# A change to a kernel

A Trainium2 kernel in Tile. Each change is traced through the code before it is run; then its result is given, and at the end why.

## The inputs

From the reference program:

~~~python
D_MODEL = 1024
BATCH = 1
SEQ = 256
DEPTH = 2
HEAD_DIM = 64
GROUP_HEADS = 4
GROUP_WIDTH = GROUP_HEADS * HEAD_DIM
N_GROUPS = 4
D_MIX = N_GROUPS * GROUP_WIDTH
NSA_HEADS = GROUP_HEADS
GDN_HEADS = GROUP_HEADS
MLSTM_HEADS = GROUP_HEADS
CMP_STRIDE = 16
CMP_BLOCK = 2 * CMP_STRIDE
CMP_HIDDEN = 256
SLC_BLOCK = 64
N_SLC = 16
N_LOCAL_SLC = 2
WINDOW = 512
Q_BLOCK = 128
FORCE = 1e6
N_BUCKETS = 32
MAX_DISTANCE = 128
SC_WIDTH = 3
GDN_CONV = 4
GDN_CHUNK = 64
MLSTM_CHUNK = 64
D_FF = 2816
N_SUBLAYERS = 3
EPS = 1e-6
D_IN = sum(s for _, s in IN_LAYOUT)
kernel_name = "hymba_style_nsa_conv_gdn_mlstm_macaron"
~~~

The reference program's inputs, by name, type and shape:

~~~text
x: float32 [1, 256, 1024]
c: float32 [1, 1024]
ada_w: float32 [2, 1024, 9216]
ada_b: float32 [2, 9216]
norm_g: float32 [2, 3, 1024]
ffn1_w13: float32 [2, 1024, 5632]
ffn1_w2: float32 [2, 2816, 1024]
ffn2_w13: float32 [2, 1024, 5632]
ffn2_w2: float32 [2, 2816, 1024]
w_in: float32 [2, 1024, 3484]
b_in: float32 [2, 3484]
q_norm_g: float32 [2, 64]
k_norm_g: float32 [2, 64]
cmp_pos: float32 [2, 32, 64]
cmp_k_w1: float32 [2, 2048, 256]
cmp_k_w2: float32 [2, 256, 64]
cmp_v_w1: float32 [2, 2048, 256]
cmp_v_w2: float32 [2, 256, 64]
t5_table: float32 [32, 4]
sc_conv_w: float32 [2, 3, 256]
gdn_conv_w: float32 [2, 4, 768]
gdn_A_log: float32 [2, 4]
gdn_dt_bias: float32 [2, 4]
gdn_norm_g: float32 [2, 64]
mlstm_f_bias: float32 [2, 4]
mlstm_norm_g: float32 [2, 64]
mix_norm_g: float32 [2, 2, 256]
w_out: float32 [2, 1024, 1024]
~~~

## The kernel

This version passes the check below. Parts that the changes do not touch are left out, as marked.

~~~python
import math
from contextlib import ExitStack
import numpy as np
import concourse.bass as bass
import concourse.tile as tile
from concourse import mybir
from concourse._compat import with_exitstack
F32 = mybir.dt.float32
F32R = mybir.dt.float32r
AF = mybir.ActivationFunctionType
ALU = mybir.AluOpType
I32 = mybir.dt.int32
# ... lines 13 to 15 left out
D = 1024
T = 256
# ... lines 18 to 20 left out
KD = D // 128
# ... lines 22 to 37 left out
FEAT = [("k0", _half("c_k", 0)), ("k1", _half("c_k", 1)), ("q0", _half("c_q", 0)), ("q1", _half("c_q", 1)),
        ("v0", _half("c_v", 0)), ("v1", _half("c_v", 1)), ("z0", _half("c_z", 0)), ("z1", _half("c_z", 1)),
        ("dq0", _half("d_q", 0)), ("dq1", _half("d_q", 1)), ("dk0", _half("d_k", 0)), ("dk1", _half("d_k", 1)),
        ("o0", _half("d_o", 0)), ("o1", _half("d_o", 1)), ("aq0", _half("a_q", 0)), ("aq1", _half("a_q", 1)),
        ("ksw", np.concatenate([COLS["a_k_slc"], COLS["a_k_win"]])),
        ("kvc", np.concatenate([COLS["a_k_cmp"], COLS["a_v_cmp"]])),
        ("c0", _half("b_c", 0)), ("c1", _half("b_c", 1)), ("x0", _half("b_x", 0)), ("x1", _half("b_x", 1)),
        ("b0", _half("b_b", 0)), ("b1", _half("b_b", 1))]
FIDX = {n: i for i, (n, _) in enumerate(FEAT)}
# ... lines 47 to 59 left out
ADA_ORDER = []
# ... lines 61 to 100 left out
def _layout(i):
# ... lines 102 to 105 left out
    a["xT"] = np.ascontiguousarray(f["x"][0].T.reshape(KD, 128, T).transpose(1, 0, 2))
    a["cb"] = np.ascontiguousarray(np.broadcast_to(f["c"].reshape(1, D), (128, D)))
    aw = f["ada_w"].transpose(0, 2, 1).reshape(L, 3, 3, 8, 128, D)
    order = np.array(ADA_ORDER)
    aw = aw[:, order[:, 0], order[:, 1], order[:, 2]]
    a["adaw"] = np.ascontiguousarray(aw)
    for n in ("ffn1", "ffn2"):
        w = np.empty((L, NF, 3, 128, 8, 128), np.float32)
        for l in range(L):
            for h in range(2):
                w[l, :, h] = f[n + "_w13"][l][:, h * FF:(h + 1) * FF].reshape(KD, 128, NF, 128).transpose(2, 1, 0, 3)
            w[l, :, 2] = f[n + "_w2"][l].reshape(NF, 128, 8, 128)
        a[n] = w.reshape(L, NF, 3, 128, 1024)
    wi = f["w_in"].reshape(L, KD, 128, -1).transpose(0, 2, 1, 3)
    a["winf"] = np.stack([wi[:, :, :, c].reshape(L, 128, 1024) for _, c in FEAT], 1)
# ... lines 121 to 125 left out
    par = np.zeros((128, L, NPL), np.float32)
# ... lines 127 to 131 left out
    for l in range(L):
        put(l, "norm", f["norm_g"][l].reshape(24, 128).T)
        put(l, "ada", f["ada_b"][l].reshape(3, 3, 8, 128)[order[:, 0], order[:, 1], order[:, 2]].T)
        put(l, "bin", np.stack([f["b_in"][l][c] for _, c in FEAT], 1))
# ... lines 136 to 156 left out
def trunk(ctx: ExitStack, tc: tile.TileContext, a: dict, out: bass.AP, dbg=None):
    nc = tc.nc
    sync = nc.sync
    class InOrder:
# ... lines 161 to 164 left out
        def __getattr__(self, name):
            f = getattr(self.engine, name)
            def call(*args, **kw):
                r = f(*args, **kw)
                if self.on and name != "dma_start":
                    if self.last is not None:
                        order(r, self.last)
# ... lines 172 to 175 left out
    const = ctx.enter_context(tc.tile_pool(name="const", bufs=1))
    wk = ctx.enter_context(tc.tile_pool(name="wk", bufs=1))
    pp = ctx.enter_context(tc.tile_pool(name="pp", bufs=1, space=PSUM))
    dp = ctx.enter_context(tc.tile_pool(name="dp", bufs=1, space=DRAM))
    BUFS = {"tc": 8, "tp": 8, "td": 4, "ta": 5, "tk": 2, "ty": 4, "smc": 12, "sma5": 1, "smd": 12, "sma": 10, "raw": 4,
            "wh": 3, "wl": 3, "bg": 3, "bx": 3, "gp": 2, "th": 5}
    PBUFS = {"ab": 2, "c": 3, "y": 3}
    def mm(o, lhsT, rhs, start=True, stop=True):
        return pe.matmul(o, lhsT, rhs, start=start, stop=stop, skip_group_check=True)
    tr = pe.transpose
    def P(name, tag):
        return pp.tile([128, 512], F32, tag=tag, bufs=PBUFS[tag], name=name)
    def TT(name, tag, dtype=F32):
        return wk.tile([128, 512], dtype, tag=tag, bufs=BUFS[tag], name=name)
    def SM(shape, name, tag, dtype=F32):
        return wk.tile(shape, dtype, tag=tag, bufs=BUFS[tag], name=name)
    def BG(name, tag="bg"):
        return wk.tile([128, 1024], F32, tag=tag, bufs=BUFS[tag], name=name)
    def split_into(hi, lo, x, eng=dve):
        act.copy(hi, x)
        eng.tensor_tensor(lo, x, hi.bitcast(F32), op=ALU.subtract)
        return hi, lo
    def split(x, shape, name, tags, eng=dve):
        hi = wk.tile(shape, F32R, tag=tags[0], bufs=BUFS[tags[0]], name=name + "h")
        lo = wk.tile(shape, F32R, tag=tags[1], bufs=BUFS[tags[1]], name=name + "l")
        return split_into(hi, lo, x, eng)
    def split_y(x, name):
        t = wk.tile([128, 2, 512], F32R, tag="ty", bufs=BUFS["ty"], name=name)
        return split_into(t[:, 0], t[:, 1], x)
    unit_no = [0]
    def raw_unit(src, n, name, tag="raw"):
        r = BG(name, tag)[:, :n]
        sync.dma_start(r, src)
        return r
    def unit(src, n, name, wide=False, eng=dve, tag="raw"):
        i = unit_no[0] = unit_no[0] + 1
        r = raw_unit(src, n, name, tag)
        return split(r, [128, n], name, ("bg", "bx") if wide and i % 2 else ("wh", "wl"), eng)
    def mm3(o, a_, b_, ca, cb, start, stop):
        mm(o, a_[0][ca], b_[0][cb], start=start, stop=False)
        mm(o, a_[0][ca], b_[1][cb], start=False, stop=False)
        mm(o, a_[1][ca], b_[0][cb], start=False, stop=stop)
    def ROW(name, dtype=F32):
        return wk.tile([4, T], dtype, tag="th", bufs=BUFS["th"], name=name)
    def F(name, tag):
        return wk.tile([128, T], F32, tag=tag, bufs=BUFS[tag], name=name)
    def order(inst, after):
        tc.add_manual_dep(inst.ins, after.ins.name,
                          mybir.DependencyInfo(mybir.DependencyClass.NoSync, mybir.DependencyReason.DATA),
                          reason="issue order")
    def dump(n, t):
        if dbg is not None and n in dbg:
            sync.dma_start(dbg[n], t)
    xT = const.tile([128, KD, T], F32, name="xT")
    hH = const.tile([128, KD, T], F32R, name="hH")
    hL = const.tile([128, KD, T], F32R, name="hL")
    hT = (hH, hL)
# ... lines 233 to 245 left out
    def load_par(l, after=None):
        PAR[l] = wk.tile([128, NPL - NP0], F32, tag="par", bufs=1, name=f"par{l}")
        if after is not None:
            order(dve.memset(PAR[l][:, 0:1], 0.0), after)
# ... lines 250 to 286 left out
    def ada_load(q, tag):
        if ada_next[0] < 72 * L:
            l, i = divmod(ada_next[0], 72)
            ada_next[0] += 1
            w = BG(f"aw{l}_{i}", tag)
            q.dma_start(w, a["adaw"][l, i])
            ada_ahead.append((w, l, i))
    def ada_use(after=None, each=False):
        if not ada_ahead:
            return
        w, l, i = ada_ahead.pop(0)
        r = dve.scalar_tensor_tensor(w, w, 1.0, cond, op0=ALU.mult, op1=ALU.mult, accum_out=mod[:, l, i:i + 1])
        if after is not None:
            order(r, after)
        norm["ada"] = r
        s, r = divmod(i, 24)
        if each:
            k, j = r // 2, 24 * s + r
            if r % 2:
                act.activation(modS[:, l, s, k:k + 1], mod[:, l, j:j + 1], AF.Identity, bias=PA(l, "ada")[:, j:j + 1])
            else:
                act.activation(modA[:, l, s, k:k + 1], mod[:, l, j:j + 1], AF.Identity, bias=biasA[:, k:k + 1],
                               scale=PA(l, "norm")[:, 8 * s + k:8 * s + k + 1])
        elif r in (15, 23):
            ada_finish(l, s, r == 23)
    def ada_step(n=1, after=None, q=pool, each=False, tag="ty"):
        for _ in range(n):
            ada_load(q, tag)
            ada_use(after, each)
# ... lines 316 to 323 left out
    def late_loads(after):
        load_par(0, after)
        order(dve.memset(cst[:, 128:129], 0.0), after)
# ... lines 327 to 330 left out
        for i in range(2):
            oh.append(TT(f"oh{i}", "tc")[:33])
            order(pool.memset(oh[i][:, 0:1], 0.0), after)
            pool.dma_start(oh[i], a["onehot"][:, 512 * i:512 * i + 512])
    def late_table(after):
        act.copy(cstR, cst[:, 0:384])
        dve.tensor_copy(Vb[:, :, 64], C("blk"))
        for i in range(2):
# ... lines 339 to 341 left out
            act.copy(s[:4], p[:4])
# ... lines 343 to 345 left out
        for g in range(2):
            cf.append(TT(f"cf{g}", "tc")[:15].rearrange("p (h t) -> p h t", h=2))
            pool.dma_start(cf[g], bass.AP(tensor=tab.tensor, offset=tab.offset + 224 + 1024 * g, ap=[[2032, 15], [512, 2], [1, T]]))
            pool.dma_start(BT[:, 2 * g:2 * g + 2], bass.AP(tensor=tabr.tensor, offset=tabr.offset + 127 + 1024 * g, ap=[[2047, 128], [512, 2], [1, T]]))
    def late_bias(after):
# ... lines 351 to 360 left out
    def par_consts(after):
        for l in range(L):
            order(dve.tensor_copy(nA[:, l], PA(l, "alog")), after)
# ... lines 364 to 366 left out
    def rsq(x, name, tag):
        shape = list(x.shape)
        y, t, p = (SM(shape, f"{name}_{c}", tag) for c in "ytp")
# ... lines 370 to 399 left out
    def summed(k):
        pool.tensor_tensor(norm["sq"][0], norm["sq"][0], norm["sq"].pop(k), op=ALU.add)
    hF = []
    def hf32(k):
        return hF[k // 4][:, k % 4]
    def early_activations(l, s):
        hF[:] = [wk.tile([128, 4, T + 1], F32, tag="ty", bufs=BUFS["ty"], name=f"hF{l}{s}{i}") for i in range(2)]
    def scaled(l, s, k):
        act.activation(hf32(k)[:, :T], xT[:, k], AF.Copy, scale=modA[:, l, s, k:k + 1])
    def shifts(l, s, k0=0, k1=KD):
        for k in range(k0, k1, 4):
            n = min(k1, k + 4) - k
            act.copy(hF[k // 4][:, k % 4:k % 4 + n, T:T + 1], modS[:, l, s, k:k + n, None])
    def normed_f(l, k):
        act.activation(hf32(k)[:, :T], hs.pop(k), AF.Identity, bias=modS[:, l, 1, k:k + 1])
    def token_sums(l, s, one=ones[:, 0:1], tag="y"):
        ms = norm["ms"] = P(f"ms{l}{s}", tag)
        sqs = list(norm["sq"].values())
# ... lines 418 to 427 left out
    def token_kept():
        act.copy(rsS, norm["rs"])
    hs = {}
    def normed_x(l, s, k):
        hs[k] = F(f"h{k}", "td")
        r = dve.scalar_tensor_tensor(hs[k], xT[:, k], modA[:, l, s, k:k + 1], rsS, op0=ALU.mult, op1=ALU.mult)
        if "ada" in norm:
            order(r, norm.pop("ada"))
    def normed_hi(l, s, k):
        act.activation(hH[:, k, :T], hs[k], AF.Identity, bias=modS[:, l, s, k:k + 1])
    def normed_lo(l, s, k):
        dve.scalar_tensor_tensor(hL[:, k, :T], hs.pop(k), modS[:, l, s, k:k + 1], hH[:, k, :T].bitcast(F32),
                                 op0=ALU.add, op1=ALU.subtract)
    def normed(l, s):
        for k in range(KD):
# ... lines 443 to 446 left out
        normed_lo(l, s, KD - 2)
        normed_lo(l, s, KD - 1)
    def early_banks():
        return [P(f"e{i}", ("c", "c", "c", "ab", "ab", "y")[i])[:, :T + 1] for i in range(6)]
    def early_step(ps, ws, group, k):
        for i in group:
            mm(ps[i], ws[i][:, 128 * k:128 * k + 128], hf32(k), start=(k == 0), stop=(k == KD - 1))
# ... lines 454 to 457 left out
    def finish(y, last, l, s, nxt):
        if nxt is not None:
# ... lines 460 to 463 left out
        for i in range(4):
            last(i)
        for d in range(KD):
            grown(y[d // 2], l, s, d)
            if nxt is None:
                sync.dma_start(out[:, d], xT[:, d])
            else:
                scaled(*nxt, d)
                square(d)
                if d:
                    summed(d)
    TAIL, AHEAD, PRE = 1, 2, 3
    ROOT, SPREAD = 9, 14
    ALL = slice(None)
    ETAG = {(0, 0): "raw", (0, 1): "raw", (1, 0): "wh", (1, 1): "wl", (2, 0): "bg", (2, 1): "bx"}
    class Half:
# ... lines 480 to 491 stand in the diff
        def high(self, f, i):
            h = self.piece(f, i, 0)
            self.part[f, i] = self.part[f, i], h
            act.copy(h, self.part[f, i][0])
        def low(self, f, i, eng):
            r, h = self.part.pop((f, i))
            o = self.piece(f, i, 1)
            eng.tensor_tensor(o, r, h.bitcast(F32), op=ALU.subtract)
            self.W[f, i] = h, o
        def unit(self, f, parts=range(3), eng=dve, tag="raw"):
            if f < NF:
                for i in parts:
                    self.load(f, i, tag)
                    self.high(f, i)
                    self.low(f, i, eng)
        def early(self, blocks, k):
            if self.e is None:
                self.e = early_banks()
            early_step(self.e, {b: self.W[b // 2, b % 2] for b in blocks}, blocks, k)
# ... lines 511 to 523 left out
        def gated_hi(self, f):
            self.G[f] = wk.tile([128, 2, T], F32R, tag="tp", bufs=BUFS["tp"], name=f"g{f}")
            act.copy(self.G[f][:, 0], self.sl[f][:, :T])
        def gated_lo(self, f):
            g = self.G[f]
            dve.tensor_tensor(g[:, 1], self.sl.pop(f)[:, :T], g[:, 0].bitcast(F32), op=ALU.subtract)
            self.G[f] = g[:, 0], g[:, 1]
        def up(self, f, p, half, k, start):
            mm3(p[:, half * T:half * T + T], self.W[f, half], hT, (ALL, slice(128 * k, 128 * k + 128)), (ALL, k), start, k == KD - 1)
        def gated(self, f, p):
            sl = self.sl[f] = F(f"sl{f}", "td")
            act.activation(sl, p[:, :T], AF.Silu)
            r = dve.tensor_mul(sl, sl, p[:, T:])
            self.gated_hi(f)
            self.gated_lo(f)
            return r
        def down(self, f, d):
            mm3(self.y[d // 2][:, (d % 2) * T:(d % 2) * T + T], self.W[f, 2], self.G[f], (ALL, slice(128 * d, 128 * d + 128)),
                (ALL, ALL), f == 0 and d % 2 == 0, f == NF - 1)
        def last(self, i):
            for f in range(NF - TAIL, NF):
                self.down(f, 2 * i)
                self.down(f, 2 * i + 1)
        def start(self, first):
            l, s = self.l, self.s
            if first:
                early_activations(l, s)
                self.first_loads()
                for e in (pe, dve, act):
                    e.switch(True)
# ... lines 554 to 562 stand in the diff
                token_spread(l, s, "c")
                token_kept()
                for k in range(KD):
                    ada_use(each=True)
                    if k == 0:
                        self.rooted_x(0)
                    if k + 1 < KD:
                        self.rooted_x(k + 1)
                    self.modulated(k)
                    for b in range(2 * PRE + 2):
                        w = self.W[b // 2, b % 2][k // 4]
                        mm(self.e[b // 2][:, (b % 2) * T:(b % 2) * T + T], w[:, 128 * (k % 4):128 * (k % 4) + 128], hf32(k)[:, :T],
                           start=(k == 0 and b % 2 == 0), stop=(k == KD - 1))
                    if k + 1 < KD:
                        ada_use(each=True)
                    dve.tensor_tensor(hL[:, k], hf32(k)[:, :T], hH[:, k].bitcast(F32), op=ALU.subtract)
                self.unit(self.pre, range(2))
            else:
                for k in range(KD):
# ... lines 582 to 594 left out
            for f in range(PRE + 1 if first else 0):
                self.gated(f, self.e[f])
            for f in range(0 if first else PRE):
# ... lines 598 to 605 left out
            for f in range(self.pre + first, self.pre + 2):
# ... lines 607 to 609 left out
        def first_loads(self):
            last = [None]
            def queued(o, i):
                r = sync.dma_start(o, i)
                if last[0] is not None:
                    order(r, last[0])
                last[0] = r
            for f in range(PRE + 1):
                for i in range(2):
                    if f < 2:
                        self.W[f, i] = [TT(f"we{f}_{i}{c}", "tc") for c in range(2)]
                    else:
                        w = BG(f"we{f}_{i}", ("wh", "wl", "bg", "bx")[2 * f + i - 4])
                        self.W[f, i] = [w[:, 0:512], w[:, 512:1024]]
            def weights(c):
                o = 256 * (c % 2)
                for f in range(PRE + 1):
                    for i in range(2):
                        queued(self.W[f, i][c // 2][:, o:o + 256], self.src[self.l, f, i][:, 256 * c:256 * c + 256])
            for j in range(2):
                queued(xT[:, 4 * j:4 * j + 4], a["xT"][:, 4 * j:4 * j + 4])
            for k in range(KD):
                for j in range(2):
                    w = BG(f"aw0_{ada_next[0]}", "raw")
                    queued(w, a["adaw"][0, ada_next[0]])
                    ada_ahead.append((w, 0, ada_next[0]))
                    ada_next[0] += 1
                if k in (0, 1, 3):
                    weights({0: 0, 1: 1, 3: 2}[k])
                if k == 4:
                    weights(3)
        def rooted_x(self, k):
            dve.tensor_mul(hf32(k)[:, :T], xT[:, k], rsS)
        def modulated(self, k):
            l, s = self.l, self.s
            act.activation(hf32(k)[:, :T], hf32(k)[:, :T], AF.Identity, bias=modS[:, l, s, k:k + 1], scale=modA[:, l, s, k:k + 1])
            act.copy(hH[:, k], hf32(k)[:, :T])
        def run(self, n_ada, first=False):
            FT = ("c", "ab", "c", "c") if first else ("c", "c", "ab", "c")
            done = 0
            for f in range(self.pre, NF):
                self.unit(f + AHEAD, range(2))
                self.unit(f + AHEAD, range(2, 3), pool)
                p = P(f"ab{f}", FT[f % 4])
# ... lines 654 to 660 stand in the diff
                    LATE[f](g)
                if f == self.pre:
                    self.y = [P(f"y{i}", "y" if i < 3 else "ab") for i in range(4)]
                while done < max(f - 1 - (f == self.pre), 0) and done < NF - TAIL:
                    for d in range(8):
                        self.down(done, d)
                    done += 1
            while done < NF - TAIL:
                for d in range(8):
                    self.down(done, d)
                done += 1
    def mixer(l, a1, a2):
        held = {}
        def bcol(n):
            i = FIDX[n]
            return PA(l, "bin")[:, i:i + 1]
        def hbcol(n):
            i = FIDX[n]
            return hb[:, l, i:i + 1]
        WORD = (0, 2)
        ready, live = {}, {}
        units = ["k0", "k1", "q0", "q1", "v0", "v1", "aq0", "aq1", "td0", "td1", "td2", "td3", "ksw", "kvc", "dq0", "dq1",
                 "b0", "b1", "c0", "c1", "x0", "x1", "h0", "h1", "dk0", "dk1", "h2", "h3", "h4", "o0", "h5", "h6", "h7", "o1",
                 "wo2", "wo3", "z0", "z1", "wo6", "wo7", "wo0", "wo1", "wo4", "wo5"]
        def load(tag):
            n = units.pop(0)
            i, d = n[:-1], n[-1]
# ... lines 688 to 694 stand in the diff
        CAP = {"raw": 4, "wh": 3, "wl": 3}
        def take(*names):
            return [ready.pop(n) for n in names]
        def biased(o, i, n):
            return act.activation(o, i, AF.Identity, bias=bcol(n))
        def tanh_half(o, i, n):
            return act.activation(o, i, AF.Tanh, bias=hbcol(n), scale=0.5)
        def hf(t, u):
            return t[:, u * T:u * T + T]
        def v2(t):
            return t.rearrange("p (j t) -> p j t", j=2)
        def v4(t):
            return t.rearrange("p (h i) -> p h i", h=4)
        def hr(u):
            return slice(64 * u, 64 * u + 64)
        def v8(t):
            return t.rearrange("p (t h d) -> p t h d", t=2, h=4)
        def turn_back(nt, name, tag):
            p = P(name, tag)
            for t in range(2):
# ... lines 715 to 722 left out
        ALL = slice(None)
        Y, wo = {}, {}
        def outp(p, g, d, u, start, stop):
            mm(p[:, (d % 2) * T:(d % 2) * T + T], wo[g][u][:, 128 * d:128 * d + 128], Y[g][:, u * T:u * T + T], start, stop)
            if d == KD - 1:
                used(f"wo{2 * g + u}")
        def placed_on(n, u, o):
            nonlocal tok, kr, qr, DQ, DK, og, zb, zS, cs, bs
            m = n + str(u)
            if n == "k":
                kr = TT("kr", "tp") if u == 0 else kr
                biased(hf(kr, u), o, ("ksw", "kvc")[u])
            elif n == "aq":
                qr = TT("qr", "tp") if u == 0 else qr
                biased(hf(qr, u), o, m)
            elif n == "dq":
                DQ = TT("DQ", "tp") if u == 0 else DQ
                biased(hf(DQ, u), o, m)
            elif n == "dk":
                DK = TT("DK", "tp") if u == 0 else DK
                dve.tensor_scalar(hf(DK, u), o, bcol(m), 0.125, op0=ALU.add, op1=ALU.mult)
            elif n == "o":
                og = TT("og", "tp") if u == 0 else og
                tanh_half(hf(og, u), o, m)
            elif n == "z":
                zb, zS = (TT("zb", "td"), TT("zS", "tp")) if u == 0 else (zb, zS)
                biased(hf(zb, u), o, m)
                tanh_half(hf(zS, u), o, m)
            elif n == "c":
                cs = TT("cs", "tp") if u == 0 else cs
                biased(hf(cs, u), o, m)
            elif n == "x":
                dve.scalar_tensor_tensor(upad[:, u, 2:], o, bcol(m), hf(cs, u), op0=ALU.add, op1=ALU.mult)
            elif n == "b":
                bs = TT("bs", "tp") if u == 0 else bs
                biased(hf(bs, u), o, m)
        def dense(name):
            banks = held["banks"]
            if name[0] == "W":
                g = int(name[1])
                wo[g] = take(f"wo{2 * g}", f"wo{2 * g + 1}")
                if g == WORD[0]:
                    for d in range(8):
                        for u in range(2):
                            outp(po[d // 2], g, d, u, u == 0 and d % 2 == 0, False)
                            yield
                    return
                for i in range(4):
                    p = banks[f"{name}.{i}"] = P(f"pw{g}{i}", "ab")
                    for d in (2 * i, 2 * i + 1):
                        for u in range(2):
                            outp(p, g, d, u, u == 0, u == 1)
                            yield
                return
            w, = take(name)
            n, u = {"ksw": ("k", 0), "kvc": ("k", 1)}.get(name) or (name[:-1], int(name[-1]))
            if n == "td":
                if u == 0:
                    for t in range(2):
                        banks[f"td{t}"] = P(f"p_td{t}", "ab")
                c = NTA + 256
                for t in range(2):
                    for k in range(2):
                        mm(banks[f"td{t}"][:, :c], hf32(2 * u + k)[:, t * 128:t * 128 + 128], w[:, k * c:k * c + c],
                           start=(u == 0 and k == 0), stop=(u == 3 and k == 1))
                        if t and k:
                            used(name)
                        yield
                return
            if u == 0:
                banks[n] = P("hid" if n == "h" else f"p_{name}", "ab")
            p = banks[n]
            if n == "h":
                s, q = divmod(u, 4)
                for c in range(4):
                    mm(p[32 * c:32 * c + 32, T * s:T * s + T], held["MV"][:, s, 4 * q + c], w[:, c * 256:c * 256 + 256],
# ... lines 799 to 812 stand in the diff
            for _ in range(n):
                next(going[name], None)
        def token_major(t):
            nonlocal tok
            if tok is None:
                tok = wk.tile([128, 2, NTA], F32, tag="tok", name="tok")
            dve.tensor_add(tok[:, t], held["banks"][f"td{t}"][:, :NTA], PA(l, "tokb"))
        def token_major_v(t):
            dve.tensor_add(dvaug[:, t, :, 0:64], held["banks"][f"td{t}"][:, NTA:NTA + 256].rearrange("p (h d) -> p h d", h=4),
                           PA(l, "dvb").rearrange("p (h d) -> p h d", h=4))
        def placed_on_all(n):
            p = held["banks"].pop(n)
            if n[0] == "W":
                i = int(n[-1])
                grown(p, l, 1, 2 * i)
                grown(p, l, 1, 2 * i + 1)
            elif n == "h":
                held["hidS"] = wk.tile([128, 512], F32, tag="hid", bufs=1, name="hidS")
                act.copy(held["hidS"], p)
            else:
                for u in range(2):
                    placed_on(n, u, hf(p, u))
        for i, n in enumerate(("gn", "mn")):
            dve.tensor_scalar(hgn[:, l, i:i + 1], PA(l, n), 0.5, None, op0=ALU.mult)
        early_activations(l, 1)
        for tag in ("raw", "raw", "raw", "raw", "wh", "wl", "wh", "wl", "bg", "bx", "wh", "wl"):
            load(tag)
        CAP["raw"] = 0
        pe6, W6 = early_banks(), {}
        z = po = None
        def undone(j):
            n = ("k0", "k1", "q0", "q1", "v0", "v1")[j]
            if j % 2 == 0:
                cvs[n[0]] = TT("cv" + n[0], "tc")
            o = hf(cvs[n[0]], j % 2)
            sh = held["sh" + n] = SM([128, 1], "sh" + n, "smd")
            dve.tensor_mul(o, pe6[j][:, :T], rsS)
            dve.tensor_add(sh, pe6[j][:, T:], bcol(n))
        def padded(n, u):
            conv_in(n, u, held[f"sh{n}{u}"], hf(cvs[n], u))
        sil, cvs = {}, {}
        KQ = BG("KQ").rearrange("p (j c t) -> p j c t", j=2, c=2)
        def conv_in(n, u, bias, src):
            if u == 0:
                held["gp" + n] = wk.tile([128, 2, 3 + T], F32, tag="gp", bufs=BUFS["gp"], name="gp" + n)
                pool.memset(held["gp" + n][:, :, 0:3], 0.0)
            act.activation(held["gp" + n][:, u, 3:], src, AF.Identity, bias=bias)
        def taps(n, u):
            j = 2 * "kqv".index(n) + u
            gp, o = held["gp" + n], hf(cvs[n], u)
# ... lines 863 to 871 left out
        AP0 = [BG(f"AP0{q}", "bx").rearrange("p (u c i) -> p u c i", u=2, c=2) for q in range(2)]
        AP1 = BG("AP1", "bx").rearrange("p (h c i) -> p h c i", h=4, c=2)
# ... lines 874 to 891 left out
        W0 = v4(BG("W0"))
        W1 = v4(TT("W1", "td"))
        As, Ti, Tt, Qs = [None, None], [None, None], [None, None], [None, None]
        def four(name, lhs, rhs, plus=False):
            p = P(name, "c")
            for h in range(4):
                s = slice(h * 128, h * 128 + 128)
# ... lines 899 to 930 left out
        def inv_u(t):
            p_at[t] = P(f"at{t}", "c")
# ... lines 933 to 935 left out
        def inv_w(t):
            if level[t] == 128:
                Tt[t] = TT(f"Tt{t}", "tc")
                act.copy(Tt[t], p_at[t])
            else:
                Tt[t] = wk.tile([128, 2, 3 + T], F32, tag="gp", bufs=BUFS["gp"], name=f"Tt{t}")[:, 0, :T]
                act.copy(Tt[t], p_at[t][:, :T])
# ... lines 943 to 950 left out
        def inv_n(t):
            Tn[t] = TT(f"T{t}", "tc")
            act.copy(ordered(Tn[t], level[t], 1), halves(Ti[t][:, T:], level[t]))
# ... lines 954 to 985 left out
        def biases(b, t, u):
            n = 128 * (t + 1)
            if u == 0:
                E = v4(TT(f"E{b}{t}", "ta")) if t == 0 else v4(BG(f"E{b}{t}", "raw"))
# ... lines 990 to 1006 left out
        def kept(b, t, s):
            pt = Pts[b, t, s] = TT(f"pt{b}{t}{s}", "ta")
            act.copy(pt, held["et", b, t, s])
# ... lines 1010 to 1016 left out
        def early(group, k):
            early_step(pe6, W6, group, k)
            if k == KD - 1:
# ... lines 1020 to 1025 left out
        a1.last(0)
        a1.last(1)
        shifts(l, 1)
        grown(a1.y[0], l, 0, 0)
        scaled(l, 1, 0)
        grown(a1.y[0], l, 0, 1)
        a1.last(2)
        a1.last(3)
        grown(a1.y[1], l, 0, 2)
        square(0)
        grown(a1.y[1], l, 0, 3)
        square(1)
        grown(a1.y[2], l, 0, 4)
# ... lines 1039 to 1046 left out
        grown(a1.y[2], l, 0, 5)
        square(5)
        grown(a1.y[3], l, 0, 6)
# ... lines 1050 to 1055 left out
        grown(a1.y[3], l, 0, 7)
# ... lines 1057 to 1105 left out
        normed_f(l, 5)
        normed_x(l, 1, 6)
        normed_f(l, 6)
        normed_x(l, 1, 7)
        normed_f(l, 7)
        step("aq0", 2)
        undone(4)
        step("aq0", 2)
        step("aq0", 4)
        step("aq1", 2)
        padded("q", 0)
        undone(0)
        undone(5)
        step("aq1", 5)
        padded("q", 1)
        taps("q", 1)
        step("aq1")
        placed_on_all("aq")
        ada_load(sync, "raw")
        ada_load(sync, "raw")
        step("td0", 4)
        undone(1)
        step("td1")
        ada_use()
        ada_load(sync, "raw")
# ... lines 1131 to 1136 stand in the diff
        step("td3", 4)
        ada_use()
        ada_load(sync, "raw")
        token_major(0)
        token_major_v(0)
        token_major(1)
        step("ksw")
        z8 = SM([128, 2, 8], "z8", "smc")
        dve.tensor_add(z8, tok[:, :, 0:8], PA(l, "dtf")[:, None, :].to_broadcast([128, 2, 8]))
        dve.tensor_scalar(z8[:, :, 4:8], z8[:, :, 4:8], -1.0, None, op0=ALU.mult)
        ex = SM([128, 2, 24], "ex", "smc")
        dve.scalar_tensor_tensor(ex[:, :, 0:8], z8, -1.0, z8, op0=ALU.mult, op1=ALU.min)
        dve.tensor_scalar(ex[:, :, 8:24], tok[:, :, 8:24], -1.0, 60.0, op0=ALU.mult, op1=ALU.min)
        token_major_v(1)
        step("ksw", 7)
# ... lines 1152 to 1157 stand in the diff
        ada_use()
        ada_load(sync, "raw")
        act.activation(ex, ex, AF.Exp)
        step("kvc")
        lt = SM([128, 2, 8], "lt", "smc")
        dve.tensor_scalar(lt, ex[:, :, 0:8], 2.0, None, op0=ALU.add)
        dve.reciprocal(lt, lt)
        dve.tensor_mul(lt, ex[:, :, 0:8], lt)
        lq = SM([128, 2, 8], "lq", "smc")
        dve.tensor_mul(lq, lt, lt)
        lp = SM([128, 2, 8], "lp", "smc")
        dve.tensor_scalar(lp, lq, ATANH[-1], None, op0=ALU.mult)
        for n in ATANH[-2::-1]:
            dve.scalar_tensor_tensor(lp, lp, n, lq, op0=ALU.add, op1=ALU.mult)
        dve.scalar_tensor_tensor(lp, lp, 1.0, lt, op0=ALU.add, op1=ALU.mult)
        sp = SM([128, 2, 8], "sp", "smc")
# ... lines 1174 to 1180 left out
        step("kvc")
        step("dq0", 2)
        step("dq0", 5)
        ada_use()
        ada_load(sync, "raw")
# ... lines 1186 to 1190 left out
        act.copy(glh, gl)
# ... lines 1192 to 1199 left out
        ada_use()
        ada_load(sync, "raw")
# ... lines 1202 to 1206 left out
        dve.tensor_tensor(na, bb, tok[:, :, 24:28], op=ALU.subtract)
        dve.tensor_tensor(aa, tok[:, :, 24:28], bb, op=ALU.subtract)
# ... lines 1209 to 1216 left out
        dve.tensor_tensor(gll, gl, glh.bitcast(F32), op=ALU.subtract)
# ... lines 1218 to 1228 left out
        def decays(t):
            for g in (glh, gll):
                ugt = TT(f"ug{t}", "tc", F32R)
                pool.tensor_tensor(v4(ugt), utb, g[:, t, :, None].bitcast(F32).to_broadcast([128, 4, 128]), op=ALU.mult)
                ug[t].append(ugt)
        decays(0)
        step("b0", 3)
        ada_use()
        ada_load(sync, "raw")
# ... lines 1238 to 1256 left out
        seg0 = BG("seg0").rearrange("p (h i) -> p h i", h=4)
# ... lines 1258 to 1270 left out
        placed_on_all("dq")
# ... lines 1272 to 1287 left out
        ada_use()
        ada_load(sync, "raw")
# ... lines 1290 to 1305 left out
        MV = wk.tile([128, 2, 16, 32], F32, tag="ty", bufs=BUFS["ty"], name="MV")
        pool.memset(MV[:, :, :, 16:], 0.0)
        for s in range(2):
            for u in range(2):
                src = kr[64 * s:64 * s + 64, T:T + 256].rearrange("p (n c) -> p n c", c=16)
                for q in range(2):
                    dve.tensor_copy(MV[64 * u:64 * u + 64, s, 8 * q:8 * q + 8, 0:15],
                                    src[:, q:q + 15, u::2].rearrange("p n c -> p c n"))
# ... lines 1314 to 1321 left out
        ada_use()
        ada_load(sync, "raw")
        act.copy(nMs[0], negM)
        step("c1", 3)
        kr_()
        for b in range(2):
            act.copy(KB[hr(1 - b), b], KB[hr(b), b])
# ... lines 1329 to 1340 left out
        ada_use()
        ada_load(sync, "raw")
# ... lines 1343 to 1345 left out
        ada_use()
        ada_load(sync, "raw")
# ... lines 1348 to 1362 left out
        ada_use()
        ada_load(sync, "raw")
        step("h0")
        biases(0, 1, 1)
        dve.tensor_tensor(nMs[1], negM, nMs[0].bitcast(F32), op=ALU.subtract)
# ... lines 1368 to 1375 left out
        mm(p_mw2, identR, negb, start=False)
# ... lines 1377 to 1390 left out
        dve.tensor_tensor(em, p_nm[:, 0:8].rearrange("p (t h) -> p t h", t=2), bb, op=ALU.subtract)
# ... lines 1392 to 1399 left out
        ada_use()
        ada_load(sync, "raw")
# ... lines 1402 to 1433 left out
        def taps_b(u):
            w = PA(l, "sconv")[:, 3 * u:3 * u + 3]
            o = hf(cs, u)
# ... lines 1437 to 1441 left out
        ada_use()
        ada_load(sync, "raw")
# ... lines 1444 to 1458 left out
        ada_use()
        ada_load(sync, "raw")
# ... lines 1461 to 1471 left out
        placed_on_all("dk")
# ... lines 1473 to 1490 left out
        ada_use()
        ada_load(sync, "raw")
# ... lines 1493 to 1515 left out
        ada_use()
        ada_load(sync, "raw")
# ... lines 1518 to 1545 left out
        ada_use()
        ada_load(sync, "raw")
# ... lines 1548 to 1553 left out
        yB = wk.tile([128, 512], F32, tag="ty", bufs=BUFS["ty"], name="yB")
        for u in range(2):
            dve.scalar_tensor_tensor(hf(yB, u), hf(cs, u), PA(l, "mixb")[:, u:u + 1], p_rb, op0=ALU.mult, op1=ALU.mult)
# ... lines 1557 to 1595 left out
        ada_use()
        ada_load(sync, "raw")
# ... lines 1598 to 1631 left out
        ada_use()
        ada_load(sync, "raw")
# ... lines 1634 to 1674 left out
        dve.tensor_mul(ks, kc, kc)
        dve.tensor_tensor(Vb[:, :, 0:64], p_kc[:, None, 64:128].to_broadcast([128, 4, 64]),
                          C("blk")[:, :, None].to_broadcast([128, 4, 64]), op=ALU.mult)
        p_mc = P("msc", "y")
        mm(p_mc[:15, 0:1], ks[0:64], ones[0:64, 0:1])
        turned(0, 0, 0)
        inv_q(1)
        xk = SM([15, 1], "xk", "sma")
        dve.tensor_scalar(xk, p_mc[:15, 0:1], 1.0 / 64, EPS, op0=ALU.mult, op1=ALU.add)
        rk = rsq(xk, "rk", "sma")
        step("W1")
        ada_use()
        dve.tensor_scalar(og, og, 1.0, hgn[:, l, 1:2], op0=ALU.add, op1=ALU.mult)
        inv_a(1)
        step("W1", 2)
        inv_v(0)
# ... lines 1691 to 1698 stand in the diff
        inv_r(1)
        step("W1")
        p_rc = P("rkc", "y")
        mm(p_rc[:, 0:15], rk.to_broadcast([15, 128]), ident[:15, 0:15])
        inv_u(1)
        for u in range(2):
            dve.scalar_tensor_tensor(kcb[hr(u), 15 * u:15 * u + 15], kc[hr(u)], gk[hr(u), l:l + 1], p_rc[hr(u), 0:15],
                                     op0=ALU.mult, op1=ALU.mult)
        step("z0", 2)
        inv_r(0)
        step("z0")
        inv_w(1)
        inv_t(1)
        step("z0", 2)
        ada_use()
        kept(0, 0, 0)
# ... lines 1715 to 1717 left out
        yD = wk.tile([128, 512], F32, tag="ty", bufs=BUFS["ty"], name="yD")
# ... lines 1719 to 1734 left out
        dve.tensor_tensor(sc, sc, mx[:, :, :, None].to_broadcast([128, 2, 4, 15]), op=ALU.subtract)
# ... lines 1736 to 1740 left out
        step("z1", 3)
        step("z1")
# ... lines 1743 to 1749 left out
        step("z1")
# ... lines 1751 to 1761 left out
        act.copy(pcs, p_ec[:, :T])
# ... lines 1763 to 1767 left out
        act.copy(U[:, 0], p_u1[:, :T].rearrange("p (h d) -> p h d", h=4))
# ... lines 1769 to 1775 left out
        step("z1", 2)
        gather(0, 0, held["pc", 0])
        inv_t(1)
        step("z1")
# ... lines 1780 to 1788 left out
        dve.tensor_tensor(vp[:, 1], vp[:, 1], p_r2[:, :T].rearrange("p (h d) -> p h d", h=4), op=ALU.subtract)
        gather(1, 0, held["pc", 1])
        yA = wk.tile([128, 512], F32, tag="ty", bufs=BUFS["ty"], name="yA")
# ... lines 1792 to 1799 left out
        act.copy(U[:, 1], p_u2[:, :T].rearrange("p (h d) -> p h d", h=4))
# ... lines 1801 to 1831 left out
        dump("yA", yA)
        step("W3", 4)
        turned_y(0)
        p_oc = turn_back(no, "oCt", "c")
        placed(0)
        Y[0] = yA
        dve.scalar_tensor_tensor(zS, zS, 1.0, zb, op0=ALU.add, op1=ALU.mult)
        placed_on_all("W3.2")
        po = [P(f"po{i}", "y" if i < 3 else "ab") for i in range(4)]
        step("W0")
        yC = wk.tile([128, 512], F32, tag="ty", bufs=BUFS["ty"], name="yC")
        dve.scalar_tensor_tensor(yC, zS, hgn[:, l, 0:1], p_oc, op0=ALU.mult, op1=ALU.mult)
        dump("yC", yC)
        Y[2] = yC
        step("W0", 3)
        step("W0", 11)
        step("W0")
# ... lines 1849 to 1855 stand in the diff
                    outp(po[i], WORD[1], d, u, False, u == 1)
        early_activations(l, 2)
        last(0)
        shifts(l, 2)
        for d in range(KD):
            if d % 2 == 0 and d < 6:
                last(d // 2 + 1)
            grown(po[d // 2], l, 1, d)
            scaled(l, 2, d)
            square(d)
            if d:
                summed(d)
        for f, i in ((3, 0), (3, 1), (4, 0), (0, 2)):
            a2.load(f, i)
        for k in range(3):
            a2.early(range(4), k)
        token_sums(l, 2)
        token_root()
        a2.early(range(4), 3)
        for k in range(4):
            a2.early((4, 5), k)
# ... lines 1877 to 1879 left out
        for k in range(4, KD):
            a2.early(range(6), k)
        for k in range(KD):
# ... lines 1883 to 1886 left out
            if k in (1, 3):
                a2.high(3, k // 2)
        normed_lo(l, 2, KD - 1)
        a2.low(3, 0, dve)
        a2.low(3, 1, dve)
        a2.high(0, 2)
        a2.low(0, 2, pool)
        a2.load(4, 1)
        a2.load(1, 2)
        for f in range(PRE):
            a2.shift(f, 0)
            a2.rooted(f, 0)
            a2.shift(f, 1)
            a2.rooted(f, 1)
            a2.silu(f)
            if f:
                a2.gate(f - 1)
                a2.gated_hi(f - 1)
            if f == 1:
                a2.high(4, 0)
                a2.low(4, 0, pool)
            if f == 2:
                a2.gated_lo(0)
        a2.gate(2)
        a2.gated_hi(2)
        a2.gated_lo(1)
        a2.gated_lo(2)
        a2.high(4, 1)
        a2.low(4, 1, dve)
        a2.high(1, 2)
        a2.low(1, 2, pool)
        pe.switch(False)
        dve.switch(False)
        act.switch(False)
        pool.switch(False)
        for f in range(2, PRE + 2):
            a2.unit(f, range(2, 3))
# ... lines 1924 to 1933 stand in the diff
        a2.run(28 if l == 0 else 8)
        finish(a2.y, a2.last, l, 2, (1, 0) if l == 0 else None)
def kernel(**inputs):
    import concourse.bacc as _bacc
    from concourse.bass_utils import run_bass_kernel_spmd as _run
    host = _layout(inputs)
    nc = _bacc.Bacc("TRN2", target_bir_lowering=False, num_devices=1)
    arrays, aps = {}, {}
    for name, arr in host.items():
        arrays[f"in_{name}_dram"] = arr
        aps[name] = nc.dram_tensor(f"in_{name}_dram", arr.shape, mybir.dt.from_np(arr.dtype), kind="ExternalInput").ap()
    out = nc.dram_tensor("out_0_dram", (128, KD, T), F32, kind="ExternalOutput").ap()
    with tile.TileContext(nc) as tc:
        trunk(tc, aps, out)
    r = _run(nc, [arrays], core_ids=[0])
    got = np.asarray(r.results[0]["out_0_dram"])
    return np.ascontiguousarray(got.transpose(1, 0, 2).reshape(D, T).T.reshape(1, T, D))
~~~

## The check

Each version is built for the chip and then run in the instruction-level simulator with its race detector on. The run must end, and the outputs must be finite and agree with the reference within bounds. A version can fail by a data race, a semaphore race, a deadlock, NaN or inf, wrong values, a read of memory that it has not written, or a refusal by the build. The simulator fills memory that was never written with NaN and refuses most reads of bytes that still belong to an earlier tile. Tile gives a tile its slot at its first write; tiles of one tag take their slots in the order in which the code first writes them, while other ready work may be reordered; a deadlock over slots is found when the kernel is built. The race detector takes semaphore waits and drains, with what follows from them, as order. Queue order serves between TensorE's matmuls and transposes, except in the row-tile case below; on another engine it does not order a compute instruction's write after an earlier compute instruction's read, whatever the distance. It also counts as data races, when nothing orders them, two engines on one PSUM bank and 32-partition quadrant, reads included; two matmuls from different row tiles of one tiling mode into one bank and quadrant; and two Pool instructions in which different Q7 cores both read or both write the same 16 partitions, the cores being counted from each operand's start partition. A wait on an engine's compute instruction covers its earlier compute instructions. Most reads of SBUF or PSUM bytes last written under another tensor's name are refused, padding included.

## Change 1, to the kernel above

~~~diff
--- before.py
+++ after.py
@@ -480,12 +480,17 @@
         def __init__(self, l, s, src):
             self.l, self.s, self.src = l, s, src
             self.W, self.G, self.sl, self.sh, self.part = {}, {}, {}, {}, {}
-            self.e = None
+            self.e, self.at = None, {}
             self.pre = PRE + (l == 0 and s == 0)
         def load(self, f, i, tag="raw"):
             self.part[f, i] = raw_unit(self.src[self.l, f, i], 1024, f"w{f}_{i}", tag)
-        def whole(self, f, i, tag):
-            self.W[f, i] = raw_unit(self.src[self.l, f, i], 1024, f"we{f}_{i}", tag)
+        def whole(self, f, i, tag, here=False, after=None):
+            w = self.W[f, i] = BG(f"we{f}_{i}", tag)
+            if here or after is not None:
+                r = dve.memset(w[:, 0:1], 0.0)
+                if after is not None:
+                    order(r, after)
+            sync.dma_start(w, self.src[self.l, f, i])
         def piece(self, f, i, j):
             t = ("bg", "bx") if (f + i) % 2 else ("wh", "wl")
             return wk.tile([128, 1024], F32R, tag=t[j], bufs=BUFS[t[j]], name=f"w{f}_{i}" + "hl"[j])
@@ -554,9 +559,9 @@
                 dve.memset(one, 1.0)
                 dve.scalar_tensor_tensor(biasA, PA(l, "ada")[:, 24 * s:24 * s + 16].rearrange("p (k c) -> p k c", c=2)[:, :, 0],
                                          1.0, PA(l, "norm")[:, 8 * s:8 * s + 8], op0=ALU.add, op1=ALU.mult)
-                ada_use(each=True)
                 for j in range(KD):
                     square(j)
+                ada_use(each=True)
                 self.e = [P(f"e{i}", ("y", "y", "y", "ab")[i]) for i in range(PRE + 1)]
                 token_sums(l, s, one, "c")
                 token_root()
@@ -654,7 +659,7 @@
                 for half in range(2):
                     for k in range(KD):
                         self.up(f, p, half, k, start=(k == 0))
-                g = self.gated(f, p)
+                g = self.at[f] = self.gated(f, p)
                 i, m = f - self.pre - 1, NF - 5 - self.pre
                 ada_step(n_ada * (i + 1) // m - n_ada * i // m if 0 <= i < m else 0, g, sync if first else pool)
                 if first and f in LATE:
@@ -688,7 +693,27 @@
             src, w = {"td": ("wtd", 2 * (NTA + 256)), "h": ("cw1", 1024), "wo": ("wout", 1024)}.get(i, ("winf", 1024))
             ready[n] = raw_unit(a[src][l, FIDX[n] if src == "winf" else int(d)], w, "w" + n, tag)
             live[n] = tag
+        split_units = [n for n in units if n[:-1] in ("dq", "b", "c", "x", "dk", "o", "z")]
+        split_live = []
+        def ahead():
+            if split_units and split_units[0] in ready and len(split_live) < (2 if split_units[0] == "z1" else 3):
+                n = split_units.pop(0)
+                split_live.append(n)
+                h, o = (wk.tile([128, 1024], F32R, tag=t, bufs=BUFS[t], name=f"w{n}{c}")
+                        for t, c in (("bx" if n == "z1" else "bg", "h"), ("bx", "l")))
+                act.copy(h, ready[n])
+                pool.tensor_tensor(o, ready[n], h.bitcast(F32), op=ALU.subtract)
+                ready[n] = h, o
+                freed(n)
+        def both(k):
+            act.copy(hH[:, k], hf32(k)[:, :T])
+            dve.tensor_tensor(hL[:, k], hf32(k)[:, :T], hH[:, k].bitcast(F32), op=ALU.subtract)
         def used(n):
+            if n in split_live:
+                split_live.remove(n)
+            else:
+                freed(n)
+        def freed(n):
             tag = live.pop(n)
             if units and not (tag in ("bg", "bx") or list(live.values()).count(tag) >= CAP[tag]):
                 load(tag)
@@ -799,14 +824,21 @@
                        start=(u == 0), stop=(q == 3))
                     if c == 3:
                         used(name)
+                        ahead()
                     yield
             else:
                 for k in range(KD):
-                    mm(hf(p, u), w[:, 128 * k:128 * k + 128], hf32(k)[:, :T], start=(k == 0), stop=(k == KD - 1))
+                    if isinstance(w, tuple):
+                        mm3(hf(p, u), w, hT, (ALL, slice(128 * k, 128 * k + 128)), (ALL, k), k == 0, k == KD - 1)
+                    else:
+                        mm(hf(p, u), w[:, 128 * k:128 * k + 128], hf32(k)[:, :T], start=(k == 0), stop=(k == KD - 1))
                     if k == KD - 1:
                         used(name)
+                    if k == 1 and name in ahead_at:
+                        ahead()
                     yield
         held["banks"], going = {}, {}
+        ahead_at = ["ksw", "kvc"] + list(split_units)
         def step(name, n=1):
             if name not in going:
                 going[name] = dense(name)
@@ -1131,6 +1163,8 @@
         taps("q", 0)
         padded("k", 0)
         step("td1", 3)
+        for k in range(4):
+            both(k)
         step("td2")
         step("td2")
         step("td2", 2)
@@ -1152,6 +1186,8 @@
         ada_use()
         ada_load(sync, "raw")
         tanh_of("q")
+        for k in range(4, KD):
+            both(k)
         step("kvc", 2)
         taps("k", 0)
         step("kvc", 4)
@@ -1691,8 +1727,8 @@
         placed_on_all("W1.2")
         step("W1")
         attended(1, 1)
-        a2.whole(0, 0, "bg")
-        a2.whole(0, 1, "bg")
+        a2.whole(0, 0, "bg", True)
+        a2.whole(0, 1, "bg", True)
         inv_u(0)
         inv_a(0)
         inv_q(0)
@@ -1849,7 +1885,7 @@
         placed_on_all("W3.3")
         wo[WORD[1]] = take(f"wo{2 * WORD[1]}", f"wo{2 * WORD[1] + 1}")
         for f, i, t in ((1, 0, "wh"), (1, 1, "bx"), (2, 0, "bx"), (2, 1, "wl")):
-            a2.whole(f, i, t)
+            a2.whole(f, i, t, True)
         def last(i):
             for d in (2 * i, 2 * i + 1):
                 for u in range(2):
@@ -1924,10 +1960,11 @@
     for l in range(L):
         if l:
             load_par(l)
-        a1, a2 = Half(l, 0, a["ffn1"]), Half(l, 2, a["ffn2"])
+        a1 = Half(l, 0, a["ffn1"])
         if l:
             for (f, i), t in ETAG.items():
-                a1.whole(f, i, t)
+                a1.whole(f, i, t, after=a2.at[8])
+        a2 = Half(l, 2, a["ffn2"])
         a1.start(l == 0)
         a1.run(28 if l == 0 else 20, first=(l == 0))
         mixer(l, a1, a2)
~~~

### Trace

1. The hunks in order.
   - `Half.__init__` gains `at`. `whole` gains `here` and `after`, which add a one-column `dve.memset` before the DMA.
   - `start`: one `ada_use(each=True)` moves behind the squares.
   - `run`: the result of `gated` is kept in `self.at[f]`.
   - `mixer`: `ahead`, `both` and `freed` are new. 14 units (dq, b, c, x, dk, o, z) get an F32R high part in "bg" and low part in "bx"; z1 has both in "bx".
   - `dense`: `mm3` for tuples, and `ahead()` at k == 1 or after an h unit.
   - `both(0..3)` follows td1, and `both(4..7)` precedes most of kvc.
   - `a2.whole(0, 0)` and `(0, 1)` in "bg", and four more in wh/bx/wl, take `here=True`.
   - Layer 1 `a1.whole` takes `after=a2.at[8]`, with the new `a2` built afterwards.

2. Does `a2.at[8]` exist, and on the right object? For l = 1 the name `a2` still holds layer 0's half, since it is rebound after the loop. Its `pre` is 3, so `run` visits f = 3, 4, ..., 21 and sets `at[8]`. Both the memset and `gated`'s `dve.tensor_mul` are on the Vector engine, and the NoSync edge points backward in code. Closed.

3. Does the memset in `whole` leave a hazard? It writes column 0, then `sync.dma_start(w, ...)` writes all 1024 columns of the same tile. Tile tracks that write after write and gives the DMA its wait. What changes is that the slot is now claimed by an instruction in the Vector stream, where the earlier version had only a DMA.

4. The moved `ada_use` in `start`: the squares read `xT`, not `mod`. `token_sums` follows both. No consumer of `mod` lies between the old and new places. Closed.

5. Who writes `hT` before `mm3` reads it? `both(k)` runs `act.copy(hH[:, k], ...)` and `dve.tensor_tensor(hL[:, k], ...)` for k = 0..3 before td2 and 4..7 inside kvc, after `normed_f(l, 7)`. The first tuple consumer is dq0, after kvc. Shapes are [128, 256] on both sides. `hL` is a subtraction on Vector with SBUF operands. Closed.

6. Operands of `ahead`: `act.copy(h, ready[n])` and `pool.tensor_tensor(o, ready[n], h.bitcast(F32))` are all SBUF, as Pool requires; the Trainium skill's PSUM page bars Pool only from PSUM. `mm3` starts at k == 0 and stops at k == 7, so the accumulation flags match the old `mm`. The start for u = 1 clears bits of a bank whose u = 0 half is already complete, and data stays. Closed.

7. Bookkeeping: `ahead` pops the unit, appends it to `split_live` and calls `freed(n)`, which loads the next unit. `used(n)` later removes it without a second `live.pop`. A unit not yet in `ready` makes `ahead` do nothing, and `dense` falls back to plain `mm`. No KeyError follows from the printed lines.

8. Slots of "bg" (`"bg": 3`). Count the holders. By hand, taking the units one after another: ksw k = 1 splits dq0; kvc splits dq1; dq0 k = 1 splits b0, giving three live h tiles; dq1 (dq0 used) splits b1; b0 splits c0. So `split_live` keeps up to three tiles, the whole tag. The printed code also places `KQ = BG("KQ")`, `seg0 = BG("seg0")` and `W0 = v4(BG("W0"))` in "bg". No hunk moves them. seg0 is made between b0 and `placed_on_all("dq")`, inside that stretch.

9. Slots of "bx" (`"bx": 3`). Up to three low parts are live, and `AP0` takes two tiles and `AP1` one. These three alone fill the tag while they live. Their first writes and last reads are in left-out lines, so exact lifetimes cannot be formed. The names and shapes (`u c i`, `h c i`, beside `KQ`'s `j c t`) fit key and query products that the triangular inverses and the later output use.

10. Is a full tag only a delay? The mixer runs with the in-order wrappers on (`pe`, `dve`, `act` are switched on, and the switches go off only after the a2 units near the end). So `act.copy(h, ...)` waiting for a "bg" slot holds every later ScalarE instruction, and the Pool low part holds every later Pool instruction. Take b0, if its k = 1 issues c0's high part. With b0, b1 live and KQ or seg0 holding the third slot, it waits for b0's last matmul. If that matmul is in a later `step`, any PE work between that reads a ScalarE result issued after the copy closes a cycle. A similar shape stands at dq0: seven steps, then `act.copy(glh, gl)` and other work before the eighth.

11. Late stretch: `a2.whole(0, 0, "bg", True)` and `(0, 1)` come after W1, before the z0 steps. z0's high part is in "bg" and, if split by then, is released only after `step("z0", 2)`. With two new whole tiles that makes three. KQ would be the fourth if `U` and `vp` still need it, as those come later. The second memset would then stall Vector until z0 ends, while PE's z0 steps are interleaved with `inv_r`, `inv_w` and `kcb`, which need Vector and ScalarE. Formerly only a DMA would have waited there.

12. z1: its split at z0 k = 1 wants two more "bx" slots beside z0's low part, exactly three. This leaves none for AP0 or AP1, though the output products (`turn_back(no, ...)`) come after z1. If any is still to be read, z1's matmuls wait on a slot released only by later PE work.

13. Weighing: semaphores and data order are Tile's, operands are legal, and values would only be finer. The weak place is slot supply: two tags of three slots now carry 28 extra tiles up to three deep beside KQ, seg0, W0, AP0 and AP1, with in-order engines turning a wait into a cycle. Deciding lifetimes are left out, so certainty is lacking; the forecast is a slot deadlock found at the build, with a pass the next likeliest if those tiles live very briefly.

Verdict before the run: it deadlocks (chance of passing: 36 in 100).

### Result

The version deadlocked.

~~~text
DeadlockException: Deadlock detected!
Tile par1_6598 (needed by I-6599, InstDMACopy from kernel.py::168) is waiting for a slot of tag 'par' of pool 'wk' (bufs=1); all of that tag's slots are held by par0_657.
Tile wh2_3095 (needed by I-3096, InstDMACopy from kernel.py::208) is waiting for a slot of tag 'wl' of pool 'wk' (bufs=3); all of that tag's slots are held by wh1_2830, wx0_2735, wx1_2773.
Tile wx0h_3091 (needed by I-3093, InstTensorCopy from kernel.py::168) is waiting for a slot of tag 'bg' of pool 'wk' (bufs=3); all of that tag's slots are held by KQ_2419, seg0_2960, wc1h_3026.
Tile wh4_3199 (needed by I-3200, InstDMACopy from kernel.py::208) is waiting for a slot of tag 'wh' of pool 'wk' (bufs=3); all of that tag's slots are held by wdk0_2924, wdk1_3030, wh0_2786.
Tile kq2_3112 (needed by I-3113, InstMatmult from kernel.py::168) is waiting for a slot of tag 'c' of pool 'pp' (bufs=3); all of that tag's slots are held by kq3_3110, kr0_3100, kr1_3101.
If the tiles on a line above must be live at the same time, raise bufs= for their tag or give some of them another tag.
  line 1983, in kernel: with tile.TileContext(nc) as tc:
~~~

## Trying a fix

Steps 8 and 10 found it: KQ, seg0 and wc1h fill "bg", so wx0h stalls ScalarE while kr0, kr1 and kq3 keep kq2 out of "c". High parts need slots whose releases come earlier in code. Steps 11 and 12 suspect the same slip for we0_0, we0_1 and z1.

~~~diff
--- before.py
+++ after.py
@@ -695,28 +695,24 @@
             live[n] = tag
         split_units = [n for n in units if n[:-1] in ("dq", "b", "c", "x", "dk", "o", "z")]
-        split_live = []
+        split_live = {}
         def ahead():
-            if split_units and split_units[0] in ready and len(split_live) < (2 if split_units[0] == "z1" else 3):
+            free = [t for t in ("wh", "wl") if t not in split_live.values() and list(live.values()).count(t) < BUFS[t]]
+            if free and split_units and split_units[0] in ready:
                 n = split_units.pop(0)
-                split_live.append(n)
-                h, o = (wk.tile([128, 1024], F32R, tag=t, bufs=BUFS[t], name=f"w{n}{c}")
-                        for t, c in (("bx" if n == "z1" else "bg", "h"), ("bx", "l")))
+                t = split_live[n] = free[0]
+                h = wk.tile([128, 1024], F32R, tag=t, bufs=BUFS[t], name=f"w{n}h")
+                o = ready[n].bitcast(F32R)
                 act.copy(h, ready[n])
                 pool.tensor_tensor(o, ready[n], h.bitcast(F32), op=ALU.subtract)
                 ready[n] = h, o
-                freed(n)
         def both(k):
             act.copy(hH[:, k], hf32(k)[:, :T])
             dve.tensor_tensor(hL[:, k], hf32(k)[:, :T], hH[:, k].bitcast(F32), op=ALU.subtract)
         def used(n):
-            if n in split_live:
-                split_live.remove(n)
-            else:
-                freed(n)
-        def freed(n):
+            split_live.pop(n, None)
             tag = live.pop(n)
             if units and not (tag in ("bg", "bx") or list(live.values()).count(tag) >= CAP[tag]):
                 load(tag)
-        CAP = {"raw": 4, "wh": 3, "wl": 3}
+        CAP = {"raw": 4, "wh": 2, "wl": 2}
         def take(*names):
             return [ready.pop(n) for n in names]
@@ -1728,6 +1724,6 @@
         step("W1")
         attended(1, 1)
-        a2.whole(0, 0, "bg", True)
-        a2.whole(0, 1, "bg", True)
+        a2.whole(0, 0, "bg")
+        a2.whole(0, 1, "bg")
         inv_u(0)
         inv_a(0)
~~~

Each of "wh" and "wl" now carries two loaded units and one high part; the low part overwrites its own loaded tile. Every claim thus waits only on uses earlier in code, and "bg" and "bx" regain their former holders in the mixer. No space is added. The risks are an F32R view of a tile that a DMA filled as F32, and four units loaded ahead instead of six, which could leave one missing. Chance of passing: 66 in 100.

The patched version was refused by the build.

~~~text
DOES NOT COMPILE: [INTERNAL_ERROR] [NCC_INLA001] Unhandled exception with message: === BIR verification failed ===
Reason: Instruction output is consumed by FP32r matmult I-2768 but is not rounded to FP32r
Instruction: I-2675
Opcode: DMACopy
Instruction Source: (DMACopy: I-2675)Source Kernel "kernel:"File "kernel.py",line 208
Output index: 0
Argument AP:
Access Pattern: [[1024,128],[1,1024]]
Offset: 0
Memory Location: {wdq0_2674}@SB<0,102976>(128x4096)#Internal DebugInfo: <wdq0_2674||[128, 1024]>
[cut]
~~~

### A second try, on top of the first

The first fault no longer shows, but the patch fell short. The BIR verifier refuses the DMACopy I-2675 into wdq0_2674, because FP32r matmult I-2768 consumes that location. `o = ready[n].bitcast(F32R)` made the loaded tile the low operand, and its F32 DMA remains an unrounded producer although Pool overwrites the bytes. The backtrace is cut. Both parts therefore need tiles written only as F32R. With two loads per tag, the third "wh" slot can hold the high part and the third "wl" slot the low part, for one split unit at a time. The next split must then follow the current unit's last matmul in code, at `k == KD - 1`, so that each claim waits on earlier code only. The loaded tile is released after its two reads. A unit taken unsplit must leave `split_units`, or it blocks the later ones.

~~~diff
--- before.py
+++ after.py
@@ -697,18 +697,21 @@
         split_live = {}
         def ahead():
-            free = [t for t in ("wh", "wl") if t not in split_live.values() and list(live.values()).count(t) < BUFS[t]]
-            if free and split_units and split_units[0] in ready:
+            free = all(list(live.values()).count(t) < BUFS[t] for t in ("wh", "wl"))
+            if free and not split_live and split_units and split_units[0] in ready:
                 n = split_units.pop(0)
-                t = split_live[n] = free[0]
-                h = wk.tile([128, 1024], F32R, tag=t, bufs=BUFS[t], name=f"w{n}h")
-                o = ready[n].bitcast(F32R)
+                split_live[n] = True
+                h, o = (wk.tile([128, 1024], F32R, tag=t, bufs=BUFS[t], name=f"w{n}{c}")
+                        for t, c in (("wh", "h"), ("wl", "l")))
                 act.copy(h, ready[n])
                 pool.tensor_tensor(o, ready[n], h.bitcast(F32), op=ALU.subtract)
                 ready[n] = h, o
+                freed(n)
         def both(k):
             act.copy(hH[:, k], hf32(k)[:, :T])
             dve.tensor_tensor(hL[:, k], hf32(k)[:, :T], hH[:, k].bitcast(F32), op=ALU.subtract)
         def used(n):
-            split_live.pop(n, None)
+            if not split_live.pop(n, False):
+                freed(n)
+        def freed(n):
             tag = live.pop(n)
             if units and not (tag in ("bg", "bx") or list(live.values()).count(tag) >= CAP[tag]):
@@ -797,4 +800,6 @@
                 return
             w, = take(name)
+            if name in split_units:
+                split_units.remove(name)
             n, u = {"ksw": ("k", 0), "kvc": ("k", 1)}.get(name) or (name[:-1], int(name[-1]))
             if n == "td":
@@ -831,5 +836,5 @@
                     if k == KD - 1:
                         used(name)
-                    if k == 1 and name in ahead_at:
+                    if k == KD - 1 and name in ahead_at:
                         ahead()
                     yield
~~~

Both parts are again tiles that ScalarE or Pool writes as F32R, which is what the verifier asks. Each tag holds at most two loads and one part, released earlier in code, so the slots should not close a cycle. One split at a time can leave a unit in plain form if the hidden steps interleave units. The risk left is a fault in a later phase that the earlier refusals kept from view. Chance of passing: 74 in 100.

The patched version passed the check.

The run confirms the split placement for the check (the patched version was not run on a chip). It gives up the overlap of each next split with the current unit's matmuls, two loads ahead, and the memset claims on the two "bg" wholes, dropped on a guess about left-out lifetimes. How many of the 14 units it still splits rests on left-out lines. "Each tag holds at most two loads" is false at the start: the opening list puts three in each.

## Why change 1 failed

The rule, from the code and the check's account of slots: the work that frees the slot a new claim needs must not itself wait, directly or through in-order streams, on that claim. Here c1's last matmul frees the slot of wc1h; it stands behind the matmul into kq2, which waits for a "c" slot whose release is stuck behind x0's copy on ScalarE. These last links are inferred from the holders in the message, since the lines that read kr0, kr1 and kq3 are left out. Before the change the mixer split none of its own units, so its work tiles did not share "bg" with such parts. The first try's refusal adds a rule of the build: a DMA from a kernel input that produces an FP32r matmul's operand must round it, even one whose bytes are overwritten later.

On a chip. The build stops while the instructions are being ordered, so no program exists and nothing reaches a chip.

The trace in hindsight. Steps 8 and 10 decided it. The actual wait was x0's high part behind c1, not the site step 10 used, "waits for b0's last matmul". Its other site, "A similar shape stands at dq0", is not in the message either. Step 8's chain, carried on from "b0 splits c0", puts x0's split at c0, while the message leaves only c1's part live; where x0 was split rests on left-out lines.

Steps 9, 11 and 12 rested on unseen lifetimes of AP0, AP1 and KQ, and no run tested them alone. The patched version removes step 11's memsets and takes step 12's z1 pair out of "bx", so its pass does not show that either was a fault. The message names no "bx" wait.

Three smaller points of the trace are false and did not decide it. Step 1's "precedes most of kvc" and step 5's "inside kvc" misplace `both(4..7)`, which stands before all eight printed steps of kvc. Step 11 puts the two wholes "after W1", but one more `step("W1")` is printed after them.

To carry over. When a change puts prefetched tiles into a tag shared with long-lived work tiles, subtract those from `bufs`, and check that the reader which frees the needed slot does not wait, directly or through an in-order stream, on the new write. A reader that stands before that write in the code is the safe case; a later one needs its chain of waits followed.
